# A change to a kernel

A Trainium2 kernel in raw Bass. Each change is traced through the code before it is run; then its result is given, and at the end why.

## The inputs

From the reference program:

~~~python
D_MODEL = 1024
BATCH = 1
SEQ = 1024
DEPTH = 2
NUM_MIXERS = 3
HEAD_DIM = 128
D_INNER = 2 * D_MODEL
MEM_HEADS = 4
MEM_LEN = 256
MIX_HEADS = D_INNER // HEAD_DIM - MEM_HEADS
A_KV_HEADS = MIX_HEADS // 3
A_GROUP = MIX_HEADS // A_KV_HEADS
A_WINDOW = 128
B_GROUPS = ((128, 1), (512, 4), (2048, 16))
NA_ROWS = 8
NA_COLS = 16
GRID_W = 64
ROPE_THETA = 500000.0
ROPE_DIMS = HEAD_DIM // 4
LN_EPS = 1e-5
ALPHA = (2 * DEPTH) ** 0.25
BETA = (8 * DEPTH) ** -0.25
NEG_INF = -1e30
N_A = len(range(0, DEPTH, NUM_MIXERS))
N_B = len(range(1, DEPTH, NUM_MIXERS))
N_C = len(range(2, DEPTH, NUM_MIXERS))
SPLIT_A = (MIX_HEADS * HEAD_DIM, A_KV_HEADS * HEAD_DIM, A_KV_HEADS * HEAD_DIM, MEM_HEADS * HEAD_DIM, D_INNER)
SPLIT_B = (len(B_GROUPS) * MIX_HEADS * HEAD_DIM, MIX_HEADS * HEAD_DIM, MIX_HEADS * HEAD_DIM, MEM_HEADS * HEAD_DIM, D_INNER)
SPLIT_C = (MIX_HEADS * HEAD_DIM, MIX_HEADS * HEAD_DIM, MIX_HEADS * HEAD_DIM, MEM_HEADS * HEAD_DIM, D_INNER)
def setup_inputs(seed: int = 0) -> dict:
    key = jax.random.key(seed)
    ks = jax.random.split(key, 12)
    nrm = jax.random.normal
    f32 = jnp.float32
    x = nrm(ks[0], (BATCH, SEQ, D_MODEL), f32)
    mem = nrm(ks[1], (BATCH, MEM_LEN, D_MODEL), f32)
    w_in_a = nrm(ks[2], (N_A, D_MODEL, sum(SPLIT_A)), f32) * D_MODEL ** -0.5
    sink_a = nrm(ks[3], (N_A, MIX_HEADS), f32)
    w_in_b = nrm(ks[4], (N_B, D_MODEL, sum(SPLIT_B)), f32) * D_MODEL ** -0.5
    w_in_c = nrm(ks[5], (N_C, D_MODEL, sum(SPLIT_C)), f32) * D_MODEL ** -0.5
    rpb_c = nrm(ks[6], (N_C, MIX_HEADS, 2 * NA_ROWS - 1, 2 * NA_COLS - 1), f32) * 0.1
    w_mkv = nrm(ks[7], (DEPTH, D_MODEL, 2 * MEM_HEADS * HEAD_DIM), f32) * D_MODEL ** -0.5
    w_out = nrm(ks[8], (DEPTH, D_INNER, D_MODEL), f32) * (D_INNER ** -0.5 * BETA)
    ln_g = 1.0 + 0.05 * nrm(ks[9], (DEPTH, D_MODEL), f32)
    ln_b = 0.02 * nrm(ks[10], (DEPTH, D_MODEL), f32)
    return {"x": x, "mem": mem, "w_in_a": w_in_a, "sink_a": sink_a, "w_in_b": w_in_b,
            "w_in_c": w_in_c, "rpb_c": rpb_c, "w_mkv": w_mkv, "w_out": w_out,
            "ln_g": ln_g, "ln_b": ln_b}
def setup_inputs(seed=0):
    import zlib
    import numpy as np
    out = dict(_drawn_inputs(seed))
    spreads = {}
    factors = {'mem': 3.847, 'sink_a': 8.0, 'w_mkv': 3.595}
    for name, (base, spread) in spreads.items():
        noise = np.random.default_rng([zlib.crc32(name.encode()), seed]).standard_normal(out[name].shape)
        drawn = base * np.exp(spread * noise) if base else spread * noise
        out[name] = __import__('jax').numpy.asarray(drawn.astype(out[name].dtype))
    for name, factor in factors.items():
        out[name] = (out[name] * factor).astype(out[name].dtype)
    return out
~~~

## The kernel

This version passes the check below. Parts that the changes do not touch are left out, as marked.

~~~python
from contextlib import ExitStack
import numpy as np
import concourse.bass as bass
from concourse import mybir
F32 = mybir.dt.float32
F32R = mybir.dt.float32r
ALU = mybir.AluOpType
ACT = mybir.ActivationFunctionType
P = 128
D = 1024
L = 1024
MEM = 256
DH = 128
HEADS = 12
MEM_HEADS = 4
KV = 4
GROUP = HEADS // KV
# ... lines 18 to 21 left out
ROPE = DH // 4
THETA = 500000.0
SCALE = DH ** -0.5
NEG = -1e30
KT = D // P
HALF = 512
TILES = L // P
# ... lines 29 to 33 left out
A_Q, A_K = 0, HEADS * DH
A_V = A_K + KV * DH
A_MQ = A_V + KV * DH
A_G = A_MQ + MEM_HEADS * DH
B_Q, B_K = 0, 3 * HEADS * DH
B_V = B_K + HEADS * DH
B_MQ = B_V + HEADS * DH
B_G = B_MQ + MEM_HEADS * DH
C_A = 2 * DEPTH * MEM_HEADS
C_MA = C_A + 8 * KV
# ... lines 44 to 49 left out
U_MA = U_A + 8 * KV
# ... lines 51 to 54 left out
T_MA = T_A + GROUP * TILES * KV
# ... lines 56 to 62 left out
X_MA = X_A + X_A_PER * KV
# ... lines 64 to 67 left out
O_MA = O_A + 2 * GROUP * KV
# ... lines 69 to 72 left out
R_B = R_A + 8 * KV
G_A = 0
G_MA = G_A + GROUP * KV
# ... lines 76 to 78 left out
class Job:
    def __init__(self, a, x, x_odd, o, stat, tiles, vbuf, fills=(), sink=None, queries=None,
                 v_use=None, mem=False, copied=None, group=0, out=0, stored=None):
        self.a, self.x, self.x_odd, self.o, self.stat = a, x, x_odd, o, stat
        self.tiles, self.vbuf, self.fills, self.sink = tiles, vbuf, fills, sink
        self.queries, self.v_use, self.mem, self.copied = queries, v_use, mem, copied
        self.group, self.out, self.stored = group, out, stored
class Segment:
    def __init__(self, c, slot, next_full, u, to=None, order=1, also=None, rope=None, gate=None,
                 job=None, combine=None, y=False):
# ... lines 89 to 97 stand in the diff
    if job is None:
        return None, None, None, None
    def due(lag):
        return s - lag if 0 <= s - lag < TILES else None
    return (s - 1 if 1 <= s <= len(job.fills) else None), due(LEAD), due(LAG_T), due(LAG_PV)
def dilated(v, d):
    return v.rearrange("p (n r) -> p r n", r=d)
def encoder(nc, x, mem, w_in_a, sink_a, w_in_b, w_mkv, w_out, ln_g, ln_b,
            rope_cos, rope_sin, mask_a, mask_b, mask_b2, identity, out):
    ctx = ExitStack()
    with ctx:
        def sb(name, shape, dt=F32):
            return ctx.enter_context(nc.sbuf_tensor(name, shape, dt))
        def sem(name):
            return ctx.enter_context(nc.semaphore(name))
        xT = sb("xT", [P, 2, KT, L], F32R)
# ... lines 114 to 116 left out
        mem_k = sb("mem_k", [P, DEPTH * MEM_HEADS, MEM])
        mem_v = sb("mem_v", [P, DEPTH * MEM_HEADS, MEM])
        head_mk = sb("head_mk", [P, MEM])
        head_mv = sb("head_mv", [P, MEM])
# ... lines 121 to 125 left out
        m_0 = sb("m_0", [P, MEM])
# ... lines 127 to 142 left out
        mv = sb("mv", [P, TILES, 2])
        rstd = sb("rstd", [P, TILES, 2])
        power = sb("power", [P, 2])
# ... lines 146 to 155 left out
        vbuf = [take(12 * DH), take(12 * DH)]
# ... lines 157 to 166 left out
        rows = work[:, 0:TILES * D].rearrange("p (t d) -> p t d", t=TILES)
        mem_rows = work[:, TILES * D:(TILES + 2) * D].rearrange("p (t d) -> p t d", t=2)
        mem_vT = gate[:, 0:MEM]
        g_row = work[:, 11 * D:12 * D]
        b_row = work[:, 12 * D:13 * D]
        bank = [ctx.enter_context(nc.psum_tensor(f"bank{i}", [P, HALF], F32)) for i in range(8)]
        PB, SB, TB, OB = bank[0:2], bank[2:4], bank[4:6], bank[6:8]
        XB = bank[4:8]
        y_dram = nc.dram_tensor("y_scratch", [NE, P, L], F32, kind="Internal").ap()
        soft_dram = nc.dram_tensor("soft_scratch", [2, 3 * TILES, P], F32, kind="Internal").ap()
# ... lines 177 to 182 stand in the diff
        w_full = [sem("w_full0"), sem("w_full1")]
        w_hi = sem("w_hi")
        w_lo = sem("w_lo")
        p_ready = [sem("p_ready0"), sem("p_ready1")]
        p_free = [sem("p_free0"), sem("p_free1")]
        xt_ready = sem("xt_ready")
        xt_hi = sem("xt_hi")
        xt_lo = sem("xt_lo")
# ... lines 191 to 223 left out
        ln_aggr = sem("ln_aggr")
        ln_eps = sem("ln_eps")
        ln_rstd = sem("ln_rstd")
        ln_step = sem("ln_step")
        ln_done = sem("ln_done")
        rows_out = sem("rows_out")
        held = sem("held")
        def a_tiles():
            tiles = []
            for t in range(TILES):
                lo, hi = max(t - 1, 0), min(t + 2, TILES)
                m0 = (lo - t + 1) * P
                tiles.append((qT[0][:, t * P:(t + 1) * P], kT[:, lo * P:hi * P], (hi - lo) * P,
                              m_a[:, m0:m0 + (hi - lo) * P],
                              [(b, P, (b - lo) * P) for b in range(lo, hi)]))
            return tiles
        def mem_tiles(q, k):
            return [(q[:, t * P:(t + 1) * P], k, MEM, m_0[:, :],
                     [(0, P, 0), (1, P, P)]) for t in range(TILES)]
        def b_tiles(g):
            q = qT[g % 2]
            tiles = []
            if g == 0:
                for t in range(TILES):
# ... lines 248 to 253 left out
                    tiles.append((q[:, t * P:(t + 1) * P], kT[:, lo:hi], hi - lo,
                                  m_b[:, m0:m0 + hi - lo], chunks))
            elif g == 1:
                qd, kd = dilated(q, 4), dilated(kT, 4)
                for r in range(4):
                    tiles.append((qd[:, r, 0:P], kd[:, r, 0:P + W_B], P + W_B,
                                  m_b[:, W_B:2 * P], [(2 * r, P, 0), (2 * r + 1, W_B, P)]))
                    tiles.append((qd[:, r, P:2 * P], kd[:, r, W_B:2 * P], P + W_B,
                                  m_b[:, 0:P + W_B], [(2 * r + 1, P, W_B), (8 + r, W_B, 0)]))
            else:
                kd = dilated(kT, 16)
                for j in range(TILES):
                    tiles.append((q[:, j * P:(j + 1) * P], kd[:, 2 * j:2 * j + 2, :], P,
                                  m_b2[:, :], [(j, P, 0)]))
            return tiles
        def whole_tiles(v, first, last):
            return [(v[:, t * P:(t + 1) * P], P) for t in range(first, last)]
# ... lines 271 to 286 left out
        def unit_a(i):
            def seg(k, **kw):
                return Segment(C_A + k + i * 8, k % 2, 16 * ((C_A + k + 1) // 2 + 1) + i * 64,
                               U_A + k + i * 8, **kw)
            r = R_A + i * 8
            segs = [seg(0, to=kT, rope=r), seg(1, to=vT)]
            for j in range(GROUP):
                segs.append(seg(2 + 2 * j, to=qT[0], rope=r + 2 + 2 * j))
                fills = [whole_tiles(vT, 0, 4), whole_tiles(vT, 4, 8)] if j == 0 else []
                x0 = 0 if j == 0 else 2 + j * TILES
                job = Job(T_A + j * TILES + i * 24, X_A + x0 + i * X_A_PER, x0 % 2,
                          O_A + 2 * j + i * 6, j, a_tiles(), vbuf[0], fills, sink=i * GROUP + j,
                          queries=r + 5 + 2 * j, v_use=U_A + 3 + i * 8, out=j,
                          stored=16 + i * 16)
                segs.append(seg(3 + 2 * j, job=job, gate=G_A + j + i * GROUP, y=True))
            return segs
        def mem_job(layer, i, tiles, values, queries, copied=None):
            before = KV if layer == 0 else KV + MEM_HEADS + HEADS
            return Job((T_MA, T_MB)[layer] + i * TILES, (X_MA, X_MB)[layer] + i * TILES, 0,
                       (O_MA, O_MB)[layer] + i * 2, 0, tiles, values, queries=queries,
                       mem=True, copied=copied, stored=16 + 16 * before + i * 16)
# ... lines 308 to 314 left out
        def memory_b():
            queries = [qT[0], qT[1], kT, qT[0]]
            place, segs = {}, []
            for n, (what, i) in enumerate(MEM_B_ORDER):
                kw = {}
                if what == "q":
                    place[i] = n
                    kw = dict(to=queries[i], combine=(HEADS - 1, n) if n < 3 else None)
# ... lines 323 to 332 left out
        def front_b(i, combine=None):
            r = R_B + i * 8
            part = [None if combine is None else (combine, n) for n in range(3)]
            return [b_seg(i, 0, to=kT, rope=r, combine=part[0]),
                    b_seg(i, 1, to=vT, also=vT16, combine=part[1]),
                    b_seg(i, 2, to=qT[0], rope=r + 2, combine=part[2])]
        def back_b(i):
            segs = []
            for g in range(3):
                job = Job(T_B + g * TILES + i * 24, X_B + X_B_G[g] + i * X_B_PER, X_B_G[g] % 2,
                          O_B + 2 * g + i * 8, g, b_tiles(g), vbuf[g % 2], b_fills(g),
                          queries=R_B + 5 + 2 * g + i * 8, v_use=U_B + 3 + i * 6, group=g, out=g,
                          stored=16 + 16 * (KV + MEM_HEADS) + i * 16 if g == 0 else None)
                if g < 2:
                    segs.append(b_seg(i, 3 + g, to=qT[(g + 1) % 2], order=(1, 16)[g],
                                      rope=R_B + 4 + 2 * g + i * 8, job=job))
                else:
                    segs.append(b_seg(i, 5, job=job, gate=G_B + i))
            return segs
        block = ctx.enter_context(nc.Block())
# ... lines 353 to 360 stand in the diff
                nc.sync.dma_start(w_raw[:, slot, :].rearrange("p (k n) -> p k n", k=KT),
                                  src).then_inc(w_full[slot], 16)
            def columns(w, col):
                return w.rearrange("(k p) n -> p k n", p=P)[:, :, bass.ds(col, P)]
            def store(j, row, y):
                sp.wait_ge(y_done, y + 2)
                sp.sem_inc(held, 1)
                nc.sync.dma_start(y_dram[bass.ds(row, 1)].rearrange("a p n -> p (a n)"),
                                  oT[j]).then_inc(stored[j], 16)
            x_rows = x[0].rearrange("(t p) d -> p t d", p=P)
# ... lines 371 to 378 stand in the diff
                if layer == 0:
                    for t, src in ((cosb, rope_cos), (sinb, rope_sin), (m_a, mask_a), (m_b, mask_b),
                                   (m_b2, mask_b2)):
                        nc.sync.dma_start(t[:, :], src).then_inc(const_in, 16)
                    nc.sync.dma_start(sinks[:, :], sink_a[0].partition_broadcast(P)
                                      ).then_inc(const_in, 16)
            def a_head(i, j):
                c = C_A + 2 + 2 * j + i * 8
                load(c, 0, columns(w_in_a[0], i * (GROUP * DH) + (A_Q + j * DH)))
                load(c + 1, 1, columns(w_in_a[0], i * (GROUP * DH) + (A_G + j * DH)))
            def a_key_value(i):
                load(C_A + i * 8, 0, columns(w_in_a[0], i * DH + A_K))
                load(C_A + 1 + i * 8, 1, columns(w_in_a[0], i * DH + A_V))
# ... lines 392 to 396 left out
            def mem_head(i):
                c = C_MA + i * 2
                load(c, 0, columns(w_in_a[0], i * DH + A_MQ))
                load(c + 1, 1, columns(w_in_a[0], i * DH + (A_G + HEADS * DH)))
            a_key_value(0)
            with sp.Fori(0, KV - 1) as i:
# ... lines 403 to 405 left out
            a_heads(KV - 1)
            mem_head(0)
            store(GROUP - 1, HEADS - 1, G_A + HEADS - 1)
            with sp.Fori(1, MEM_HEADS) as i:
                mem_head(i)
                store(0, i + (HEADS - 1), i + (G_MA - 1))
            def branch(layer, totals, residual, ahead, dst):
                w = w_out[layer].rearrange("(e p) n -> e p n", p=P)
                c0, y0 = (C_OA, C_OB)[layer], layer * 2 * NE
# ... lines 415 to 425 left out
                def load_pairs(h, first, last):
                    with sp.Fori(first // 2, last // 2) as pair:
# ... lines 428 to 436 left out
                store(0, NE - 1, (G_MA, G_MB)[layer] + MEM_HEADS - 1)
                load_pairs(0, 2, 8)
                sp.wait_ge(stored[0], 16 + 16 * totals[0])
                if layer == 1:
                    sp.wait_ge(rows_out, 16 * TILES)
                nc.sync.dma_start(rows[:, 0:4, :], residual[:, 0:4, :]).then_inc(res_in, 16)
                nc.sync.dma_start(g_row, ln_g[layer].partition_broadcast(P)).then_inc(gb_in, 16)
                nc.sync.dma_start(b_row, ln_b[layer].partition_broadcast(P)).then_inc(gb_in, 16)
                load_pairs(0, 8, NE)
                load_pairs(1, 0, 8)
                nc.sync.dma_start(rows[:, 4:8, :], residual[:, 4:8, :]).then_inc(res_in, 16)
                load_pairs(1, 8, NE)
                ahead()
                with sp.Fori(0, TILES) as t:
                    sp.wait_ge(ln_done, t + (layer * TILES + 1))
                    sp.sem_inc(held, 1)
                    nc.sync.dma_start(dst[bass.ds(t, 1)].rearrange("a p d -> p (a d)"),
                                      rows[:, bass.ds(t, 1), :].rearrange("p a d -> p (a d)")
                                      ).then_inc(rows_out, 16)
            def b_load(i, k, col):
                load(C_B + k + i * 6, k % 2, columns(w_in_b[0], i * DH + col))
            def exchange_statistics(i):
# ... lines 459 to 464 left out
                for g, d in enumerate(DIL):
                    for a in range(2):
                        src = soft_dram[a, g * TILES:(g + 1) * TILES, :].rearrange("t n -> (t n)")
                        nc.sync.dma_start(
                            soft_in[:, a, g, :].rearrange("b (r m) -> b r m", r=d),
                            src.rearrange("(r b m) -> b r m", r=d, b=BLOCKS)
# ... lines 471 to 480 left out
            branch(0, (KV + MEM_HEADS, KV, KV), x[0].rearrange("(t p) d -> p t d", p=P),
                   lambda: (b_load(0, 0, B_K), b_load(0, 1, B_V)), x1_dram)
            b_load(0, 2, B_Q)
            b_load(0, 3, B_Q + HEADS * DH)
            b_load(0, 4, B_Q + 2 * HEADS * DH)
            b_load(0, 5, B_G)
            with sp.Fori(0, HEADS - 1) as i:
# ... lines 488 to 491 left out
                b_load(i + 1, 3, B_Q + HEADS * DH)
                exchange_weights(i)
                b_load(i + 1, 4, B_Q + 2 * HEADS * DH)
                store(0, i, i + G_B)
                b_load(i + 1, 5, B_G)
            def mem_load(n):
                what, i = MEM_B_ORDER[n]
                col = B_MQ + i * DH if what == "q" else B_G + (HEADS + i) * DH
                load(C_MB + n, n % 2, columns(w_in_b[0], col))
# ... lines 501 to 512 left out
            branch(1, (KV + MEM_HEADS + HEADS + MEM_HEADS, KV, KV),
# ... lines 514 to 517 left out
        def _(pool):
            nc.gpsimd.memset(m_0[:, :], 0.0).then_inc(consts, 1)
            nc.gpsimd.memset(power[:, 0:1], LN_EPS).then_inc(consts, 1)
            nc.gpsimd.memset(power[:, 1:2], -0.5).then_inc(consts, 1)
            pool.wait_ge(consts, 3)
            pool.wait_ge(t_free, X_A + 2)
            with pool.Fori(0, MEM_HEADS) as i:
                pool.wait_ge(pv_done, i * TILES + T_MA)
                pool.sem_inc(held, 1)
                nc.gpsimd.tensor_copy(head_mk[:, :], mem_k[:, bass.ds(i, 1), :]
                                      .rearrange("p a n -> p (a n)")).then_inc(memkv, 1)
# ... lines 529 to 553 stand in the diff
                    pe.wait_ge(xt_lo, first + f + 1)
                    for k in range(4):
                        mm = nc.tensor.transpose(XB[f % BANKS_X][:, k * P:(k + 1) * P],
                                                 src[:, t, (k0 + k) * P:(k0 + k + 1) * P],
                                                 ident[:, :])
                    mm.then_inc(xt_ready, 1)
            def step(dst, cols, slot, k):
                w_h = w_split[:, slot, 0, k * P:(k + 1) * P]
                w_l = w_split[:, slot, 1, k * P:(k + 1) * P]
                nc.tensor.matmul(dst, w_h, xT[:, 0, k, cols], start=(k == 0), stop=False)
                nc.tensor.matmul(dst, w_h, xT[:, 1, k, cols], start=False, stop=False)
                return nc.tensor.matmul(dst, w_l, xT[:, 0, k, cols], start=False,
                                        stop=(k == KT - 1))
            def values(job, f):
                if f == 0:
                    pe.wait_ge(p_free[0], job.v_use)
                    pe.wait_ge(p_free[1], job.v_use)
# ... lines 571 to 573 left out
                for n, (src, rows_) in enumerate(job.fills[f]):
                    mm = nc.tensor.transpose(TB[(job.x_odd + f) % 2][0:rows_, n * P:(n + 1) * P],
                                             src, ident[:, :])
                mm.then_inc(t_ready, 1)
            def scores(job, t):
                q, k, n, _, _ = job.tiles[t]
                if job.mem:
                    if t == 0 and job.copied is not None:
                        pe.wait_ge(memkv, job.copied)
                    if t % 4 == 0:
                        pe.wait_ge(p_free[t // 4], job.queries)
# ... lines 585 to 591 left out
            def transposes(job, t):
# ... lines 593 to 595 left out
                for c, (_, keys, k0) in enumerate(job.tiles[t][4]):
# ... lines 597 to 599 left out
            def outputs(job, t):
                h, chunks = t // 4, job.tiles[t][4]
# ... lines 602 to 604 left out
                for c, (v, keys, _) in enumerate(chunks):
                    mm = nc.tensor.matmul(OB[h][:, (t % 4) * P:(t % 4 + 1) * P],
                                          job.vbuf[0:keys, v * DH:(v + 1) * DH],
                                          pT[t % 2][0:keys, c * P:(c + 1) * P],
                                          start=(c == 0), stop=(c == len(chunks) - 1))
                mm.then_inc(pv_done, 1)
            def statistics(i, a):
                pe.wait_ge(o_free, i * 8 + (O_B + 7 + a))
                if a == 0:
                    pe.wait_ge(exp_done, i * 24 + (T_B + 24))
                pe.sem_inc(held, 1)
# ... lines 616 to 625 stand in the diff
                    if k == KT - 1:
                        mm.then_inc(p_ready[h], 1)
                    if seg.combine is not None and seg.combine[1] == 0 and 1 <= s < 3:
                        statistics(seg.combine[0], s - 1)
                    fill, t_s, t_t, t_o = riding(seg.job, s)
                    if fill is not None:
                        values(seg.job, fill)
                    if t_o is not None:
                        outputs(seg.job, t_o)
                    if t_t is not None:
                        transposes(seg.job, t_t)
                    if t_s is not None:
                        scores(seg.job, t_s)
            def branch(layer):
                c0, y0 = (C_OA, C_OB)[layer], layer * 2 * NE
                def out_e(h, e, slot, first, last):
                    pe.wait_ge(w_lo, h * NE + e + (c0 + 3))
                    pe.wait_ge(y_lo, h * NE + e + (y0 + 3))
                    for b in range(8):
                        t, cols = b // 2, slice((b % 2) * HALF, (b % 2 + 1) * HALF)
                        if first:
                            pe.wait_ge(z_free, h * 8 + (layer * 16 + b + 1))
                        y_h = y_split[:, slot, 0, t * P:(t + 1) * P]
                        y_l = y_split[:, slot, 1, t * P:(t + 1) * P]
                        mm = nc.tensor.matmul(bank[b][:, :], y_h, w_split[:, slot, 0, cols],
                                              start=first, stop=False)
# ... lines 652 to 659 left out
                pe.wait_ge(p_free[0], (U_MA, U_MB)[layer] + 2 * MEM_HEADS + 1)
                pe.wait_ge(p_free[1], (U_MA, U_MB)[layer] + 2 * MEM_HEADS + 1)
                pe.wait_ge(s_free, (T_MA, T_MB)[layer] + MEM_HEADS * TILES + 2)
                pe.wait_ge(t_free, (X_MA, X_MB)[layer] + MEM_HEADS * TILES + 2)
                pe.wait_ge(o_free, (O_MA, O_MB)[layer] + 2 * MEM_HEADS + 2)
                with pe.Fori(0, 2) as h:
                    out_e(h, 0, 0, True, False)
                    with pe.Fori(1, NE - 1, 2) as e:
# ... lines 668 to 676 stand in the diff
                    pe.wait_ge(w_lo, i * 2 + (kv + 3))
                    pe.wait_ge(p_free[kv], i + 1)
# ... lines 679 to 695 stand in the diff
                for seg in unit_mem(i):
                    run(seg)
            branch(0)
            def row_ready(f):
# ... lines 700 to 708 stand in the diff
                    run(seg)
            for seg in back_b(HEADS - 1):
                run(seg)
            for seg in memory_b():
                run(seg)
            branch(1)
        @block.scalar
        def _(act):
            act.sem_inc(p_free[0], 1)
            act.sem_inc(p_free[1], 1)
# ... lines 719 to 723 left out
            def split_hi(slot, full):
                act.wait_ge(w_full[slot], full)
                nc.scalar.copy(w_split[:, slot, 0, :], w_raw[:, slot, :]).then_inc(w_hi, 1)
            def columns_hi(tiles, first, column0):
                for f in range(2 * tiles):
                    t, k0 = f // 2, 4 * (f % 2)
                    act.wait_ge(xt_ready, first + f + 1)
                    nc.scalar.copy(xT[:, 0, k0:k0 + 4, t * P:(t + 1) * P],
                                   XB[f % BANKS_X][:, :].rearrange("p (k n) -> p k n", k=4)
                                   ).then_inc(xt_hi, 1)
            def values(job, f):
                rows_ = job.fills[f][0][1]
                n = len(job.fills[f]) * P
                v0 = sum(len(g) for g in job.fills[:f]) * DH
                act.wait_ge(t_ready, job.x + (f + 1))
                nc.scalar.copy(job.vbuf[0:rows_, v0:v0 + n],
                               TB[(job.x_odd + f) % 2][0:rows_, 0:n]).then_inc(t_free, 1)
            def exponential(job, t):
                n = job.tiles[t][2]
                c0 = 1 if job.sink is None else 0
# ... lines 744 to 747 left out
            def transposed(job, t):
                n = len(job.fills) + t
                src, chunks = TB[(job.x_odd + n) % 2], job.tiles[t][4]
                whole = sum(keys == P for _, keys, _ in chunks)
                act.wait_ge(t_ready, job.x + (n + 1))
                cp = nc.scalar.copy(pT[t % 2][:, 0:whole * P], src[:, 0:whole * P])
                if whole < len(chunks):
                    cp = nc.scalar.copy(pT[t % 2][0:W_B, whole * P:(whole + 1) * P],
                                        src[0:W_B, whole * P:(whole + 1) * P])
# ... lines 757 to 765 left out
            def output_half(job, h):
                if h == 0 and job.stored is not None:
                    act.wait_ge(stored[job.out], job.stored)
                act.wait_ge(pv_done, job.a + 4 * (h + 1))
                nc.scalar.copy(in_group_order(oT[job.out], job.group, h),
                               group_bank(OB[h], job.group)).then_inc(o_free, 1)
            def project_half(seg, h):
                act.wait_ge(p_ready[h], seg.u + 1)
                if seg.gate is not None:
                    if h == 0:
                        act.wait_ge(y_done, seg.gate + 1)
                    nc.scalar.activation(gate[:, h * HALF:(h + 1) * HALF], PB[h][:, :], ACT.Tanh,
                                         scale=0.5).then_inc(tanh_done, 1)
                    return
                cp = nc.scalar.copy(half_in_order(seg.to, seg.order, h),
                                    like_order(PB[h][:, :], seg.order))
                if seg.also is not None:
                    cp = nc.scalar.copy(half_in_order(seg.also, 16, h), like_order(PB[h][:, :], 16))
                cp.then_inc(p_free[h], 1)
            def statistics(i, a):
# ... lines 786 to 788 left out
                nc.scalar.copy(soft_rows[:, a, :], OB[a][0:3 * TILES, 0:P]).then_inc(o_free, 1)
            def exponentials(i):
                act.wait_ge(comb, i * COMB_STEPS + 6)
                nc.scalar.activation(weight[:, :, :], weight[:, :, :], ACT.Exp).then_inc(comb_exp, 1)
            def run(seg):
                for s in range(STEPS):
                    fill, t_s, t_t, t_o = riding(seg.job, s)
                    if fill is not None:
                        values(seg.job, fill)
                    if seg.combine is not None:
# ... lines 799 to 805 stand in the diff
                    if t_t is not None:
                        transposed(seg.job, t_t)
                    if t_s is not None:
# ... lines 809 to 815 stand in the diff
                    output_half(seg.job, 1)
            def branch(layer, more):
                c0, y0 = (C_OA, C_OB)[layer], layer * 2 * NE
                def y_tile(n, slot, full):
                    act.wait_ge(y_full[slot], full)
                    nc.scalar.copy(y_split[:, slot, 0, :], y_raw[:, slot, :]).then_inc(y_hi, 1)
                def next_w(n, slot, full):
                    act.wait_ge(out_step, n + (y0 + 1))
                    act.wait_ge(w_full[slot], full)
                    nc.scalar.copy(w_split[:, slot, 0, :], w_raw[:, slot, :]).then_inc(w_hi, 1)
                f_w, f_y = 16 * (c0 // 2), 16 * (y0 // 2)
                y_tile(0, 0, f_y + 16)
                with act.Fori(0, 2 * NE - 2, 2) as n:
# ... lines 829 to 835 left out
                if more:
                    next_w(n + 1, 0, n * 8 + (f_w + 32))
                act.wait_ge(br_ready, 16 * (layer + 1))
            split_hi(0, 16)
            columns_hi(2, 0, 0)
            with act.Fori(0, DEPTH * MEM_HEADS) as i:
                for kv in range(2):
                    if kv == 0:
                        split_hi(1, i * 16 + 16)
                    else:
# ... lines 846 to 855 stand in the diff
                                   .rearrange("p a n -> p (a n)"), TB[f][:, 0:P]
                                   ).then_inc(t_free, 1)
            columns_hi(TILES, 4, 0)
            with act.Fori(0, KV) as i:
                for seg in unit_a(i):
                    run(seg)
            with act.Fori(0, MEM_HEADS) as i:
                for seg in unit_mem(i):
                    run(seg)
# ... lines 865 to 867 left out
            for seg in front_b(0):
                run(seg)
            with act.Fori(0, HEADS - 1) as i:
                for seg in back_b(i) + front_b(i + 1, combine=i):
                    run(seg)
            for seg in back_b(HEADS - 1):
                run(seg)
            for seg in memory_b():
                run(seg)
            branch(1, False)
        @block.vector
        def _(dve):
            dve.sem_inc(w_lo, 2)
            dve.sem_inc(xt_lo, BANKS_X)
# ... lines 882 to 891 left out
            def columns_lo(first, f0, f1):
                for f in range(f0, f1):
                    t, k0 = f // 2, 4 * (f % 2)
                    dve.wait_ge(xt_hi, first + f + 1)
                    nc.vector.tensor_tensor(xT[:, 1, k0:k0 + 4, t * P:(t + 1) * P],
                                            XB[f % BANKS_X][:, :].rearrange(
                                                "p (k n) -> p k n", k=4),
                                            xT[:, 0, k0:k0 + 4, t * P:(t + 1) * P].bitcast(F32),
                                            ALU.subtract).then_inc(xt_lo, 1)
            swap = [(i + ROPE // 2) % ROPE for i in range(ROPE)]
            def rotate(seg, h):
# ... lines 903 to 911 left out
                dve.wait_ge(p_free[h], seg.u + 2)
# ... lines 913 to 917 left out
                nc.vector.tensor_tensor(v, a, b, ALU.add).then_inc(rope_done, 1)
            def project_half(seg, h):
                if seg.rope is not None:
                    rotate(seg, h)
                if seg.gate is not None:
                    cols = slice(h * HALF, (h + 1) * HALF)
                    dve.wait_ge(tanh_done, seg.gate * 2 + (h + 1))
                    nc.vector.scalar_tensor_tensor(out=gate[:, cols], in0=gate[:, cols], scalar=1.0,
                                                   in1=PB[h][:, :], op0=ALU.add, op1=ALU.mult
                                                   ).then_inc(p_free[h], 1)
            def mask(job, t):
                n, m = job.tiles[t][2], job.tiles[t][3]
                dve.wait_ge(s_ready, job.a + (t + 1))
                dve.sem_inc(held, 1)
                src = SB[t % 2][:, 0:n]
                if m.ndim != src.ndim:
                    raise AssertionError
                nc.vector.tensor_tensor_reduce(s_sb[t % 3][:, 1:1 + n], src, m, 1.0, -3.0e38,
                                               ALU.add, ALU.max, rmax[:, job.stat, t:t + 1]
                                               ).then_inc(s_free, 1)
            def bias(job, t):
                dve.wait_ge(s_free, job.a + (t + 3))
                r, n = rmax[:, job.stat, t:t + 1], nmax[:, job.stat, t:t + 1]
                if job.sink is None:
# ... lines 942 to 950 left out
            def normalise(job, t):
                n = job.tiles[t][2]
# ... lines 953 to 956 left out
            def combine_weights(i):
# ... lines 958 to 981 left out
                nc.vector.tensor_tensor(w_sum[:, :], weight[:, 0, :], weight[:, 1, :], ALU.add
                                        ).then_inc(comb, 1)
                dve.wait_ge(comb, n + 8)
                nc.vector.tensor_tensor(w_sum[:, :], w_sum[:, :], weight[:, 2, :], ALU.add
# ... lines 986 to 992 left out
            def combine_outputs(i):
# ... lines 994 to 997 left out
                dve.wait_ge(comb, n + 13)
                nc.vector.tensor_tensor(oT[0], oT[0], oT[1], ALU.add).then_inc(comb, 1)
                dve.wait_ge(comb, n + 15)
                nc.vector.tensor_tensor(oT[0], oT[0], oT[2], ALU.add).then_inc(comb, 1)
                dve.wait_ge(comb, n + 16)
                nc.vector.tensor_tensor(oT[0], oT[0], gate, ALU.mult).then_inc(y_done, 1)
            def run(seg):
                job = seg.job
# ... lines 1006 to 1014 stand in the diff
                        for b in range(3):
                            nc.vector.tensor_copy(s_sb[b][:, 0:1],
                                                  sinks_raw[:, bass.ds(job.sink, 1)])
                    if job is not None and LEAD <= s <= LEAD + TILES:
                        if t is not None:
                            mask(job, t)
                        if s > LEAD:
                            invert(job, s - LEAD - 1)
                        if t is not None:
                            bias(job, t)
                        if s > LEAD:
# ... lines 1026 to 1032 stand in the diff
                    dve.wait_ge(o_free, job.o + 4)
                    dve.wait_ge(p_free[1], seg.u + 2)
                    nc.vector.scalar_tensor_tensor(out=oT[job.out], in0=oT[job.out], scalar=0.5,
                                                   in1=gate, op0=ALU.mult, op1=ALU.mult
                                                   ).then_inc(y_done, 1)
            def branch(layer, more):
                c0, y0 = (C_OA, C_OB)[layer], layer * 2 * NE
                def y_tile(n, slot):
                    dve.wait_ge(y_hi, n + (y0 + 1))
# ... lines 1042 to 1047 left out
                def add(h):
                    dve.wait_ge(res_in, 16 * (2 * layer + h + 1))
                    for b in range(8):
                        t, cols = 4 * h + b // 2, slice((b % 2) * HALF, (b % 2 + 1) * HALF)
                        dve.wait_ge(br_ready, layer * 16 + h * 8 + b + 1)
                        nc.vector.scalar_tensor_tensor(out=rows[:, t, cols], in0=rows[:, t, cols],
                                                       scalar=ALPHA, in1=bank[b][:, :],
                                                       op0=ALU.mult, op1=ALU.add
                                                       ).then_inc(z_free, 1)
                def statistics(t):
                    n = layer * TILES + t
                    dve.wait_ge(z_free, 8 + 2 * n + 2)
                    for k in range(2):
                        nc.vector.bn_stats(stats[:, t, k, :], rows[:, t, k * HALF:(k + 1) * HALF]
                                           ).then_inc(ln_stat, 1)
                    dve.wait_ge(ln_stat, 2 * n + 2)
                    nc.vector.bn_aggr(mv[:, t, :], stats[:, t, :, :].rearrange("p a b -> p (a b)")
                                      ).then_inc(ln_aggr, 1)
                def norm(t):
                    n = layer * TILES + t
                    dve.wait_ge(ln_rstd, n + 1)
                    nc.vector.tensor_scalar(rows[:, t, :], rows[:, t, :], mv[:, t, 0:1],
                                            rstd[:, t, 1:2], ALU.subtract, ALU.mult
                                            ).then_inc(ln_step, 1)
                    dve.wait_ge(ln_step, 2 * n + 1)
                    dve.wait_ge(gb_in, 32 * (layer + 1))
                    nc.vector.tensor_tensor(rows[:, t, :], rows[:, t, :], g_row,
                                            ALU.mult).then_inc(ln_step, 1)
                y_tile(0, 0)
                with dve.Fori(0, NE - 2, 2) as n:
# ... lines 1078 to 1081 left out
                add(0)
                for n in range(8):
                    step(NE + n, (n + 1) % 2)
                    if n < 4:
                        statistics(n)
                    else:
                        norm(n - 4)
                with dve.Fori(NE + 8, 2 * NE - 2, 2) as n:
                    step(n, 1)
                    step(n + 1, 0)
                step(2 * NE - 2, 1)
# ... lines 1093 to 1105 stand in the diff
                split_lo(1, i * 2 + 1)
                split_lo(0, i * 2 + 2)
            columns_lo(4, 0, 2 * TILES)
            dve.wait_ge(const_in, 16 * 7)
            nc.vector.tensor_scalar(sinks_raw[:, :], sinks[:, :], 1.0 / SCALE, None,
                                    ALU.mult).then_inc(sink_consts, 1)
            nc.vector.tensor_scalar(sinks_neg[:, :], sinks[:, :], -1.0, None,
                                    ALU.mult).then_inc(sink_consts, 1)
            dve.wait_ge(sink_consts, 2)
            with dve.Fori(0, KV) as i:
                for seg in unit_a(i):
                    run(seg)
            with dve.Fori(0, MEM_HEADS) as i:
# ... lines 1119 to 1125 stand in the diff
                for seg in back_b(i) + front_b(i + 1, combine=i):
                    run(seg)
            for seg in back_b(HEADS - 1):
                run(seg)
            for seg in memory_b():
                run(seg)
            branch(1, False)
def shape_constants():
# ... lines 1134 to 1150 left out
_INS = ["x", "mem", "w_in_a", "sink_a", "w_in_b", "w_mkv", "w_out", "ln_g", "ln_b"]
# ... lines 1152 to 1166 left out
~~~

## The check

Each version is built for the chip and then run in the instruction-level simulator with its race detector on. The run must end, and the outputs must be finite and agree with the reference within bounds. A version can fail by a data race, a semaphore race, a deadlock, NaN or inf, wrong values, a read of memory that it has not written, or a refusal by the build. The simulator fills memory that was never written with NaN and refuses most reads of bytes that still belong to an earlier tile. The race detector takes semaphore waits and drains, with what follows from them, as order. Queue order serves between TensorE's matmuls and transposes, except in the row-tile case below; on another engine it does not order a compute instruction's write after an earlier compute instruction's read, whatever the distance. It also counts as data races, when nothing orders them, two engines on one PSUM bank and 32-partition quadrant, reads included; two matmuls from different row tiles of one tiling mode into one bank and quadrant; and two Pool instructions in which different Q7 cores both read or both write the same 16 partitions, the cores being counted from each operand's start partition. A wait on an engine's compute instruction covers its earlier compute instructions. Most reads of SBUF or PSUM bytes last written under another tensor's name are refused, padding included.

## Change 1, to the kernel above

~~~diff
--- before.py
+++ after.py
@@ -89,9 +89,9 @@
         self.c, self.slot, self.next_full, self.u = c, slot, next_full, u
         self.to, self.order, self.also, self.rope, self.gate = to, order, also, rope, gate
         self.job, self.combine, self.y = job, combine, y
+        self.split = 0 if combine is not None and combine[1] == 2 else 12
 STEPS = 2 * KT
 LEAD, LAG_T, LAG_PV = 3, 6, 8
-SPLIT = 12
 BANKS_X = 4
 COMB_STEPS = 16
 def riding(job, s):
@@ -177,6 +177,7 @@
         weight_dram = nc.dram_tensor("weight_scratch", [3, L], F32, kind="Internal").ap()
         x1_dram = nc.dram_tensor("x1_scratch", [TILES, P, D], F32, kind="Internal").ap()
         const_in = sem("const_in")
+        mem_in = [sem("mem_in0"), sem("mem_in1")]
         row_in = sem("row_in")
         consts = sem("consts")
         sink_consts = sem("sink_consts")
@@ -353,8 +354,9 @@
         @block.sync
         def _(sp):
             nc.sync.dma_start(ident[:, :], identity).then_inc(const_in, 16)
-            nc.sync.dma_start(mem_rows, mem[0].rearrange("(t p) d -> p t d", p=P)
-                              ).then_inc(row_in, 16)
+            for t in range(MEM // P):
+                nc.sync.dma_start(mem_rows[:, t, :], mem[0, t * P:(t + 1) * P, :]
+                                  ).then_inc(mem_in[t], 16)
             def load(c, slot, src):
                 sp.wait_ge(w_lo, c + 1)
                 sp.sem_inc(held, 1)
@@ -371,8 +373,8 @@
             for layer in range(DEPTH):
                 with sp.Fori(0, MEM_HEADS) as h:
                     c = h * 2 + layer * MEM_HEADS * 2
-                    load(c, 0, columns(w_mkv[layer], h * DH))
-                    load(c + 1, 1, columns(w_mkv[layer], h * DH + MEM_HEADS * DH))
+                    load(c, 0, columns(w_mkv[layer], h * DH + MEM_HEADS * DH))
+                    load(c + 1, 1, columns(w_mkv[layer], h * DH))
                     if layer == 1:
                         nc.sync.dma_start(rows[:, bass.ds(h * 2, 2), :],
                                           x_rows[:, bass.ds(h * 2, 2), :]).then_inc(row_in, 16)
@@ -529,25 +531,29 @@
                 nc.gpsimd.tensor_copy(head_mv[:, :], mem_v[:, bass.ds(i, 1), :]
                                       .rearrange("p a n -> p (a n)")).then_inc(memkv, 1)
             def norms(layer):
-                for t in range(TILES + 1):
+                def last_step(t):
+                    pool.wait_ge(ln_step, 2 * (layer * TILES + t + 1))
+                    nc.gpsimd.tensor_tensor(rows[:, t, :], rows[:, t, :], b_row,
+                                            ALU.add).then_inc(ln_done, 1)
+                for t in range(TILES):
                     n = layer * TILES + t
-                    if t < TILES:
-                        pool.wait_ge(ln_aggr, n + 1)
-                        nc.gpsimd.tensor_tensor(rstd[:, t, 0:1], mv[:, t, 1:2], power[:, 0:1],
-                                                ALU.add).then_inc(ln_eps, 1)
-                        pool.wait_ge(ln_eps, n + 1)
-                        nc.gpsimd.tensor_tensor(rstd[:, t, 1:2], rstd[:, t, 0:1], power[:, 1:2],
-                                                ALU.pow).then_inc(ln_rstd, 1)
-                    if t > 0:
-                        pool.wait_ge(ln_step, 2 * n)
-                        nc.gpsimd.tensor_tensor(rows[:, t - 1, :], rows[:, t - 1, :], b_row,
-                                                ALU.add).then_inc(ln_done, 1)
+                    if t == 4:
+                        last_step(3)
+                    pool.wait_ge(ln_aggr, n + 1)
+                    nc.gpsimd.tensor_tensor(rstd[:, t, 0:1], mv[:, t, 1:2], power[:, 0:1],
+                                            ALU.add).then_inc(ln_eps, 1)
+                    pool.wait_ge(ln_eps, n + 1)
+                    nc.gpsimd.tensor_tensor(rstd[:, t, 1:2], rstd[:, t, 0:1], power[:, 1:2],
+                                            ALU.pow).then_inc(ln_rstd, 1)
+                    if t % 4 > 0:
+                        last_step(t - 1)
+                last_step(TILES - 1)
             norms(0)
             norms(1)
         @block.tensor
         def _(pe):
-            def rows_to_columns(src, tiles, first, ready=None):
-                for f in range(2 * tiles):
+            def rows_to_columns(src, f0, f1, first, ready=None):
+                for f in range(f0, f1):
                     t, k0 = f // 2, 4 * (f % 2)
                     if ready is not None:
                         ready(f)
@@ -616,10 +622,12 @@
                 nc.tensor.transpose(OB[a][0:3 * TILES, 0:P],
                                     soft[:, a].rearrange("p g t -> p (g t)"), ident[:, :]
                                     ).then_inc(soft_t, 1)
-            def run(seg):
+            def run(seg, second_half=None):
                 pe.wait_ge(w_lo, seg.c + 3)
                 for s in range(STEPS):
                     h, k = s // KT, s % KT
+                    if s == KT and second_half is not None:
+                        second_half()
                     if k == 0:
                         pe.wait_ge(p_free[h], seg.u + 1)
                     mm = step(PB[h][:, :], slice(h * HALF, (h + 1) * HALF), seg.slot, k)
@@ -668,9 +676,8 @@
                         out_e(h, e, 1, False, False)
                         out_e(h, e + 1, 0, False, False)
                     out_e(h, NE - 1, 1, False, True)
-            pe.wait_ge(row_in, 16)
             pe.wait_ge(const_in, 16)
-            rows_to_columns(mem_rows, 2, 0)
+            rows_to_columns(mem_rows, 0, 4, 0, lambda f: pe.wait_ge(mem_in[f // 2], 16))
             pe.wait_ge(xt_lo, 4 + BANKS_X)
             with pe.Fori(0, DEPTH * MEM_HEADS) as i:
                 for kv in range(2):
@@ -679,17 +686,22 @@
                     for k in range(KT):
                         mm = step(PB[kv][:, 0:MEM], slice(0, MEM), kv, k)
                     mm.then_inc(p_ready[kv], 1)
-                pe.wait_ge(p_free[1], i + 2)
+                pe.wait_ge(p_free[0], i + 2)
                 for f in range(2):
                     pe.wait_ge(t_free, i * 2 + (f + 1))
                     nc.tensor.transpose(TB[f][:, 0:P], mem_vT[:, f * P:(f + 1) * P],
                                         ident[:, :]).then_inc(t_ready, 1)
-            pe.wait_ge(row_in, 16 * 5)
+            pe.wait_ge(row_in, 16 * 4)
             pe.wait_ge(const_in, 16 * 7)
             pe.wait_ge(t_free, X_A + 2)
-            rows_to_columns(rows, TILES, 4)
-            pe.wait_ge(xt_lo, 4 + 16 + BANKS_X)
-            with pe.Fori(0, KV) as i:
+            def x_half(first, h, ready=None):
+                rows_to_columns(rows, h * TILES, (h + 1) * TILES, first, ready)
+                pe.wait_ge(xt_lo, first + (h + 1) * TILES + BANKS_X)
+            x_half(4, 0)
+            run(unit_a(0)[0], lambda: x_half(4, 1))
+            for seg in unit_a(0)[1:]:
+                run(seg)
+            with pe.Fori(1, KV) as i:
                 for seg in unit_a(i):
                     run(seg)
             with pe.Fori(0, MEM_HEADS) as i:
@@ -700,9 +712,9 @@
                 pe.wait_ge(ln_done, f // 2 + 1)
                 if f < BANKS_X:
                     pe.wait_ge(z_free, 8 + 8 + 5 + f)
-            rows_to_columns(rows, TILES, 20, row_ready)
-            pe.wait_ge(xt_lo, 4 + 16 + 16 + BANKS_X)
-            for seg in front_b(0):
+            x_half(20, 0, row_ready)
+            run(front_b(0)[0], lambda: x_half(20, 1, row_ready))
+            for seg in front_b(0)[1:]:
                 run(seg)
             with pe.Fori(0, HEADS - 1) as i:
                 for seg in back_b(i) + front_b(i + 1, combine=i):
@@ -799,7 +811,7 @@
                         i, part = seg.combine
                         if part == 0 and 1 <= s < 3:
                             statistics(i, s - 1)
-                        if part == 1 and s == 1:
+                        if part == 0 and s == 14:
                             exponentials(i)
                     if s == KT:
                         project_half(seg, 0)
@@ -809,7 +821,7 @@
                         exponential(seg.job, t_s)
                     if seg.job is not None and s == LAG_PV + 4:
                         output_half(seg.job, 0)
-                    if s == SPLIT:
+                    if s == seg.split:
                         split_hi((seg.slot + 1) % 2, seg.next_full)
                 project_half(seg, 1)
                 if seg.job is not None:
@@ -846,10 +858,10 @@
                         split_hi(0, i * 16 + 32)
                     act.wait_ge(p_ready[kv], i + 1)
                     if kv == 0:
+                        nc.scalar.copy(mem_vT, PB[0][:, 0:MEM]).then_inc(p_free[0], 1)
+                    else:
                         nc.scalar.copy(mem_k[:, bass.ds(i, 1), :].rearrange("p a n -> p (a n)"),
-                                       PB[0][:, 0:MEM]).then_inc(p_free[0], 1)
-                    else:
-                        nc.scalar.copy(mem_vT, PB[1][:, 0:MEM]).then_inc(p_free[1], 1)
+                                       PB[1][:, 0:MEM]).then_inc(p_free[1], 1)
                 for f in range(2):
                     act.wait_ge(t_ready, i * 2 + (f + 1))
                     nc.scalar.copy(mem_v[:, bass.ds(i, 1), f * P:(f + 1) * P]
@@ -1006,9 +1018,9 @@
                 for s in range(STEPS):
                     if seg.combine is not None:
                         i, part = seg.combine
-                        if part == 1 and s == 0:
+                        if part == 0 and s == 13:
                             combine_weights(i)
-                        if part == 2 and s == 0:
+                        if part == 2 and s == 1:
                             combine_outputs(i)
                     _, t, _, _ = riding(job, s)
                     if job is not None and job.sink is not None and s == LEAD - 1:
@@ -1026,7 +1038,7 @@
                             normalise(job, s - LEAD - 1)
                     if s == KT + 1:
                         project_half(seg, 0)
-                    if s == SPLIT:
+                    if s == seg.split:
                         split_lo((seg.slot + 1) % 2, seg.c + 1)
                 project_half(seg, 1)
                 if seg.y:
@@ -1093,13 +1105,15 @@
                 if more:
                     split_lo(0, c0 + 2 * NE)
                 add(1)
-                for t in range(4, TILES + 1):
+                if more:
+                    columns_lo(20, 0, TILES)
+                for t in range(4, TILES + 2):
                     if t < TILES:
                         statistics(t)
-                    if t > 4:
+                    if 4 < t <= TILES:
                         norm(t - 1)
-                    if more and t < TILES:
-                        columns_lo(20, 2 * (t - 4), 2 * (t - 4) + 2)
+                    if more and t > 5:
+                        columns_lo(20, 2 * (t - 2), 2 * (t - 2) + 2)
             split_lo(0, 0)
             columns_lo(0, 0, 4)
             with dve.Fori(0, DEPTH * MEM_HEADS) as i:
@@ -1119,7 +1133,6 @@
                 for seg in unit_mem(i):
                     run(seg)
             branch(0, True)
-            columns_lo(20, TILES, 2 * TILES)
             for seg in front_b(0):
                 run(seg)
             with dve.Fori(0, HEADS - 1) as i:
~~~

### Trace

1. Hunks in order.
- `Segment.split` is 0 for combine part 2 and 12 otherwise; it replaces `SPLIT` on ACT and DVE (`w_split`, `w_hi`, `w_lo`).
- `mem_in[0..1]` are new; two DMAs fill `mem_rows`, and `row_in` loses one increment.
- K and V columns of `w_mkv` swap slots 0 and 1.
- Pool `norms` is reordered, with `last_step(3)` before tile 4's work.
- PE `rows_to_columns` takes a range; `run` takes `second_half`; `x_half` is new; `unit_a(0)` is peeled.
- ACT `exponentials` moves to part 0, s=14; `mem_vT` comes from PB[0] and `mem_k` from PB[1].
- DVE `combine_weights` moves to part 0, s=13; `combine_outputs` to part 2, s=1.
- DVE `branch` does all sixteen `columns_lo(20, ...)` steps itself.

2. Early split: can ACT overwrite `w_split[(slot+1)%2]` while PE still reads it for the previous segment? At s=0 ACT has already passed that segment's `project_half(seg, 1)`, which waits `p_ready[1] >= u+1`. That increment sits on the last matmul (k = KT-1, h = 1), so both halves have been read. DVE's lo write follows `w_hi` by split_lo's role, though its body is left out; the passing code uses it with the same argument `seg.c + 1`. The slot is free.

3. Can the early split starve? Segment 2 of head i+1 needs chunk 3 loaded. SP prints `b_load(i + 1, 3, ...)` before `exchange_weights(i)` and before `store(0, i, ...)`. Load 3 waits `w_lo >= c+1`, meaning chunk 1's lo split, done in segment 0 at s=12. DVE does `split_lo` at s=0 and `combine_outputs` at s=1, so the split does not stand behind the weights' round trip. In `memory_b` the corresponding SP lines (501 to 512) are left out.

4. `combine_weights` at part 0, s=13. PE and ACT issue the statistics at s=1 and 2 of the same segment. `exchange_statistics(i)` must stand in the omitted lines 488 to 491, along with chunks 0, 1 and 2. Chunk 2's load needs chunk 0's split, done in the preceding segment, so SP reaches the exchange. DVE then waits for ACT's exponentials at s=14, and ACT waits `comb >= i*16+6`. Before that ACT has done `project_half(seg, 0)` at s=8 and `split_hi` at s=12; DVE's split is also at 12, and DVE's rotation of half 0 at s=9 needs only ACT's half-0 copy. ACT's half-1 copy and DVE's half-1 rotation come after both on their queues. No cycle among printed waits. Whether the weight buffers alias rotation scratch cannot be read from the printed lines.

5. Memory input. `mem_rows[:, t, :]` and `mem[0, t*P:(t+1)*P, :]` are both [128, 1024]. PE runs f=0..3 with `mem_in[f // 2] >= 16`: f=0,1 on tile 0 and f=2,3 on tile 1. Each semaphore has a single DMA, so 16 is its full count, the only value that the Trainium skill's DMA page accepts as landed. `row_in` now receives four DMAs of rows, and PE waits 16*4, the full total.

6. K/V swap. Slot 0 holds V, so PB[0] holds V transposed and ACT copies it to `mem_vT` with `p_free[0]`. PE waits `p_free[0] >= i+2`: one initial increment plus i+1 copies; i=0 gives 2, i=7 gives 9. Could the next `mem_vT` copy overtake PE's transposes? ACT waits `t_ready >= i*2+2` in each iteration before the next copy. `mem_k` is written before the two `t_free` copies, so Pool's `t_free >= X_A + 2` covers it. `split_hi(0, ...)` in kv=1 follows ACT's wait on `p_ready[0]`. The swap is consistent.

7. `x_half(4, 0)`: f=0..7 covers tiles 0..3, columns 0..511, and then `xt_lo >= 4+8+4 = 16`: initial 4, memory 4, eight new. `run` steps s=0..7 read just those columns with `slice(0, 512)`. At s=8 `x_half(4, 1)` does f=8..15 and waits 24, the old constant. ACT must finish sixteen `columns_hi` before its first `project_half`; does PE's first half need that? `p_free[0] >= U_A+1` is met by the memory copies and `w_lo` by the last memory splits, so PE reaches s=8 unaided. ACT and DVE write columns 512 and up only after the transposes of `x_half(4, 1)`, and these are disjoint from PE's first-half reads. Overwriting the memory columns 0..255 follows `xt_ready`, which covers PE's earlier matmuls.

8. Banks 4..7 during the second half: each transpose waits `xt_lo >= first+f+1`, so f=8 on bank 4 waits until DVE is done with f=4. PB[0] is bank 0 and its group ended at k=7. Segment 0 has no job, so TB and OB are idle. PE's `Fori(1, KV)` follows units with i=0, with the same counts as before.

9. Layer 0 tail. DVE's `columns_lo(20, 0, 8)` now comes before `statistics(4)`; it needs tiles 0..3, hence `ln_done` 4. The old Pool order would have waited `ln_aggr >= 5` before that fourth step, a circle. The new Pool does `last_step(3)` first, waiting `ln_step >= 8`, and norms 0..3 ran before `add(1)`. That suspicion closes.

10. The remaining trips.
- t=5: statistics 5, norm 4 (Pool's tile 4 pow is ready).
- t=6: norm 5, then `columns_lo(20, 8, 10)`, needing `ln_done` 5. Pool at its t=5 needs `ln_aggr` 6 (had) and `ln_step` 10 (norm 4).
- t=7: f=10,11 need last_step(5), after `ln_aggr` 7 and norm 5, both had.
- t=8: norm 7, f=12,13 need last_step(6), after `ln_aggr` 8 and norm 6.
- t=9: f=14,15 need last_step(7), after norm 7.

All sixteen are covered once, replacing the removed call after `branch(0, True)`. In layer 1 `more` is false and t=9 does nothing; Pool's `ln_step` 24 at its t=4 is met by norms 0..3.

11. PE's first half in layer B writes bank 0, which DVE's `add(1)` read. `row_ready` for f=3 waits `z_free >= 24`, that is 8 + 16, all banks read, and it precedes the run. ACT's layer-1 columns are in omitted lines 865 to 867; their sixteen transposes keep the old order. ACT's first write in `front_b(0)` follows them if they stand there, so no write into the `work` area can precede PE's reads of `rows`.

12. Weighing: no printed line gives a fault. The riskiest new access is PE's bank-0 half product started before the second half of xT exists; `pe.wait_ge(xt_lo, first + (h + 1) * TILES + BANKS_X)` closes it, with `z_free` 24 for layer B. The residue is the hidden bodies around the earlier combine. The forecast is a pass.

Verdict before the run: it passes the check (chance of passing: 86 in 100).

### Result

The version passed the check.

## Why change 1 passed

A near version failed with a semaphore race:

~~~text
SemaphoreRace: PE (I-1085) waits for semaphore $101 row_in >= 16, which can be met by SP (I-53) (incremented it to 16) and also by SP (I-54) (incremented it to 32): on hardware the wait may pass after either.
~~~

From that version to this one:

~~~diff
--- before.py
+++ after.py
@@ -178,4 +178,5 @@
         x1_dram = nc.dram_tensor("x1_scratch", [TILES, P, D], F32, kind="Internal").ap()
         const_in = sem("const_in")
+        mem_in = [sem("mem_in0"), sem("mem_in1")]
         row_in = sem("row_in")
         consts = sem("consts")
@@ -356,5 +357,5 @@
             for t in range(MEM // P):
                 nc.sync.dma_start(mem_rows[:, t, :], mem[0, t * P:(t + 1) * P, :]
-                                  ).then_inc(row_in, 16)
+                                  ).then_inc(mem_in[t], 16)
             def load(c, slot, src):
                 sp.wait_ge(w_lo, c + 1)
@@ -677,5 +678,5 @@
                     out_e(h, NE - 1, 1, False, True)
             pe.wait_ge(const_in, 16)
-            rows_to_columns(mem_rows, 0, 4, 0, lambda f: pe.wait_ge(row_in, 16 * (f // 2 + 1)))
+            rows_to_columns(mem_rows, 0, 4, 0, lambda f: pe.wait_ge(mem_in[f // 2], 16))
             pe.wait_ge(xt_lo, 4 + BANKS_X)
             with pe.Fori(0, DEPTH * MEM_HEADS) as i:
@@ -691,5 +692,5 @@
                     nc.tensor.transpose(TB[f][:, 0:P], mem_vT[:, f * P:(f + 1) * P],
                                         ident[:, :]).then_inc(t_ready, 1)
-            pe.wait_ge(row_in, 16 * 6)
+            pe.wait_ge(row_in, 16 * 4)
             pe.wait_ge(const_in, 16 * 7)
             pe.wait_ge(t_free, X_A + 2)
~~~

The memory rows now arrive by two DMAs, and PE starts on tile 0 before tile 1 has landed. The place that could most easily break is the wait for tile 0. The near version put both DMAs on `row_in` and waited `16 * (f // 2 + 1)`, so for f=0 and 1 PE waited for 16. The message names that wait, `row_in >= 16`, and says it can be met by SP (I-53) or by SP (I-54): two DMAs in flight, and the count does not say which one landed.

The Trainium skill's DMA page states the rule: each DMA posts up to 16 separate increments, two DMAs in flight on one semaphore can fill each other's count, and the remedy is one semaphore for each in-flight buffer. PE could therefore transpose tile 0 with parts of it stale.

This version gives each DMA its own semaphore: `.then_inc(mem_in[t], 16)` and `lambda f: pe.wait_ge(mem_in[f // 2], 16)`. Each semaphore gets one DMA, so 16 is its full total. `row_in` keeps the four layer-1 loads of `rows`, and `pe.wait_ge(row_in, 16 * 4)` waits for all of them, which no subset can meet. Six became four because the two memory DMAs left that semaphore.

On a chip. No chip run of this version is shown, and a pass in the simulator leaves that open.

The trace in hindsight. The forecast was right. Step 5 decided it: one DMA per `mem_in` semaphore, and 16*4 as the full `row_in` total. The closing step instead named the bank-0 product as riskiest; that place held too.

Recounted and correct: `p_free[0]` 2 and 9 in step 6, `xt_lo` 16 and 24 in step 7, `z_free` 24 in step 11, and the sixteen `columns_lo` steps of step 10.

Steps 2, 3, 4 and 11 rested partly on left-out lines (the `split_lo` body, SP lines 488 to 491 and 501 to 512, ACT lines 865 to 867). The pass settles those doubts for the simulator.

To carry over. When one DMA is split so that a consumer can start on the first part, check that the wait for that part is on a semaphore whose uncounted increments are each ordered after the wait or after the increments that the wait counts, and that waits on the old semaphore are recounted without the increments that left it.
